# A change to a kernel

A Trainium2 kernel in raw Bass. Each change is traced through the code before it is run; then its result is given, and at the end why.

## The inputs

From the reference program:

~~~python
D_MODEL = 1024
BATCH = 1
SEQ = 512
DEPTH = 2
N_MIXERS = 2
HEAD_DIM = 64
A_Q_HEADS = 12
A_KV_HEADS = 4
A_GROUP = A_Q_HEADS // A_KV_HEADS
WINDOW = 128
BLOCK = 128
SPAN = BLOCK + 2 * WINDOW
B_HEADS = 12
GRID_W = 64
NB_ROWS_MAX = 8
NB_COLS = 16
MEM_HEADS = 4
MEM_LEN = 256
N_BUCKETS = 32
MAX_DISTANCE = 128
D_FF = -(-8 * D_MODEL // (3 * 256)) * 256
RMS_EPS = 1e-6
A_IN = (A_Q_HEADS + 2 * A_KV_HEADS + MEM_HEADS) * HEAD_DIM
B_IN = (3 * B_HEADS + MEM_HEADS) * HEAD_DIM
MIX_WIDTH = (A_Q_HEADS + MEM_HEADS) * HEAD_DIM
NEG = -1e30
DEPTH_2 = 1
DIL_GROUPS = ((128, 1), (512, 4), (2048, 16))
DIL_HEADS_PER_GROUP = 4
N_DIL_HEADS = DIL_HEADS_PER_GROUP * len(DIL_GROUPS)
N_SB_HEADS = 8
DIL_WIDTH = N_DIL_HEADS * HEAD_DIM
DIL_OUT_WIDTH = DIL_HEADS_PER_GROUP * HEAD_DIM
SB_WIDTH = N_SB_HEADS * HEAD_DIM
D_FF_2 = 4 * D_MODEL
NEG_INF = -1e30
IN_COLS = 3 * DIL_WIDTH + 3 * SB_WIDTH + 2 * D_MODEL
_drawn_inputs = setup_inputs
def setup_inputs(seed=0):
    out = dict(first_inputs(seed))
    for name, value in second_inputs(seed + 1).items():
        if name != "x":
            out[name + "_2"] = value
    return out
def setup_inputs(seed=0):
    import zlib
    import numpy as np
    out = dict(_drawn_inputs(seed))
    spreads = {}
    factors = {'sink_a': 8.0,
     'norm_mix_g_2': 8.0,
     'b_gate_2': 8.0,
     'norm_mlp_g_2': 5.097,
     'norm_final_g_2': 2.895}
    for name, (base, spread) in spreads.items():
        noise = np.random.default_rng([zlib.crc32(name.encode()), seed]).standard_normal(out[name].shape)
        drawn = base * np.exp(spread * noise) if base else spread * noise
        out[name] = __import__('jax').numpy.asarray(drawn.astype(out[name].dtype))
    for name, factor in factors.items():
        out[name] = (out[name] * factor).astype(out[name].dtype)
    return out
~~~

## The kernel

This version passes the check below. Parts that the changes do not touch are left out, as marked.

~~~python
import math
from contextlib import ExitStack
import numpy as np
import concourse.bass as bass
from concourse import mybir
P = 128
D = 1024
S = 512
DC = D // P
HD = 64
MEM = 256
FF = 2816
# ... lines 13 to 23 left out
    def __init__(self, tiles, width=S, stair=False):
        self.tiles, self.width, self.stair = tiles, width, stair
    def after(self, k):
        return self.tiles[k][-1][0] + 1
def program(nc, t, out):
# ... lines 29 to 66 left out
    with ExitStack() as ctx:
        at = [(nc.sbuf_base + 31) // 32 * 32]
# ... lines 69 to 85 left out
        K = 1024
# ... lines 87 to 89 left out
        q_buf = place("q_buf", [P, DC, S], F32, low)
# ... lines 91 to 98 left out
        pt_short = place("pt_short", [P, 4, S], F32, low + 28 * K)
# ... lines 100 to 123 left out
        sb_ql = place("sb_ql", [P, 2, S], F32R, at[0])
# ... lines 125 to 129 left out
        pts_short = [pt_short[:, i, :] for i in range(4)]
        sq_sum = place("sq_sum", [P, S])
        rstd = place("rstd", [P, S])
        rstd_mem = place("rstd_mem", [P, MEM])
        col = place("col", [P, 8])
        col_mem = place("col_mem", [P, 2])
        sb_qk = place("sb_qk", [P, 4, S], F32, at[0])
        mk = place("mk", [P, 2, 2, MEM])
# ... lines 138 to 143 left out
        zero_bias = place("zero_bias", [P, MEM])
# ... lines 145 to 148 left out
        sums = place("sums", [P, 4, 2, 4])
# ... lines 150 to 155 left out
        assert at[0] <= nc.sbuf_usable_end, at[0]
        ps = [ctx.enter_context(nc.psum_tensor(f"bank{i}", [P, 512], F32)) for i in range(8)]
# ... lines 158 to 175 left out
        s_ready, s_masked, p_exp = sem("s_ready"), sem("s_masked"), sem("p_exp")
        den_done, rden_done, p_ready = sem("den_done"), sem("rden_done"), sem("p_ready")
        t_ready, pt_copied, pv_done = sem("t_ready"), sem("pt_copied"), sem("pv_done")
        o_hi_done, o_ready = sem("o_hi_done"), sem("o_ready")
# ... lines 180 to 186 left out
        def reordered(layer, dst, src):
            if layer == 0:
                return dst.rearrange("p (q r) -> p r q", q=GRID), src.rearrange("p (r q) -> p r q", q=GRID)
            return dst.rearrange("p (r q) -> p q r", q=GRID), src.rearrange("p (q r) -> p q r", q=GRID)
# ... lines 191 to 194 left out
        def classed(dst, src):
            return dst.rearrange("p (r j) -> p j r", r=4), src.rearrange("p (j r) -> p j r", r=4)
        def unclassed(dst, src):
            return dst.rearrange("p (j r) -> p r j", r=4), src.rearrange("p (r j) -> p r j", r=4)
        def bank_in(phase, i):
            if phase == 2 and i == 7:
                return ps[6]
            return ps[(i + 4) % 8] if phase == 1 else ps[i]
# ... lines 203 to 210 left out
            return ps[new + k] if k < 4 else ps[old + k - 3] if k < 7 else ps[new + (k - 7) % 4]
        def bank_before(st, k):
            if not st.stair or k >= 11:
                return k - 4
            return k - 7
        class Step:
            def __init__(self, pair, pair_no, qtile, pieces, vs, biased, blocks=None, key_rows=None):
                self.pair, self.pair_no, self.qtile, self.pieces, self.vs = pair, pair_no, qtile, pieces, vs
# ... lines 219 to 231 stand in the diff
            steps = []
# ... lines 233 to 239 stand in the diff
                    steps.append(Step(6 + c, 6 + c, i, [both], vs, False))
            return steps
        def window_steps():
            steps = []
            for c in range(6):
# ... lines 245 to 261 stand in the diff
        def grid_steps():
            steps = []
            spans = [(0, 192, 256, ((0, P), (64, P)), (0, 1), (slice(0, 64), slice(0, P))),
                     (64, 256, 0, ((0, P), (P, P)), (1, 2), (slice(0, P), slice(0, P))),
                     (192, 256, 0, ((0, P), (P, P)), (2, 3), (slice(0, P), slice(0, P))),
                     (320, 192, 448, ((0, P), (64, P)), (3, 0), (slice(0, P), slice(64, P)))]
            for c in range(6):
# ... lines 269 to 275 stand in the diff
            return steps + mem_steps(1)
        def dilated_steps():
            steps = []
            for p in range(2):
                for i in range(4):
                    near, own = P * min(i + 1, 2), 32 * (i + 1)
                    width, b0 = near + 2 * own, (0, 192, 576, 1024)[i]
                    lo_t = max(0, i - 1)
                    blocks = [(first, P) for first in range(0, near, P)] + [(near, own), (near + own, own)]
                    both, vs = [], []
                    for half in range(2):
                        r_ = rows(half)
                        scores = [(slice(0, P), 0, near, q_buf[r_, p, P * i:P * i + P],
                                   k2_buf[r_, p, P * lo_t:P * lo_t + near])]
                        of = [v_buf[:, kt, P * p + 64 * half:P * p + 64 * half + 64] for kt in range(lo_t, i + 1)]
                        n = len(of)
                        for g in (1, 2):
                            c = 2 * g + p
                            for r in range(4):
                                cols = slice(32 * r, 32 * r + 32)
                                scores.append((cols, near + own * (g - 1), own,
                                               q_buf[r_, c, P * r + 32 * i:P * r + 32 * i + 32],
                                               k2_buf[r_, c, P * r:P * r + own]))
# ... lines 299 to 305 stand in the diff
        attention = [window_steps(), grid_steps(), dilated_steps()]
        pt_bufs = [pts_short, pts_short, pts_dil]
        S_LAG_T, S_LAG_V = 2, 3
        def prob_of(phase, s, half):
            return probs_short[2 * (s % 3) + half]
        def pt_of(phase, s, half):
            return pt_bufs[phase][2 * (s % 2) + half]
        STICK = {0: (0, 0, 0), 1: (1, 0, 512), 3: (1, 384, 896), 2: (2, 0, 1024)}
# ... lines 314 to 316 left out
        def _(sp):
# ... lines 318 to 322 left out
            def load_x(part):
                cs = slice(2 * part, 2 * part + 2)
# ... lines 325 to 348 left out
        def _(pool):
            nc.gpsimd.memset(ones[:, :], 1.0).then_inc(ones_set, 1)
            nc.gpsimd.memset(raw[:, 1, :P], -1.0).then_inc(consts_set, 1)
            nc.gpsimd.memset(zero_bias[:, :], 0.0).then_inc(consts_set, 1)
# ... lines 353 to 363 left out
            def sum_kept(n, kept, width):
                pool.wait_ge(sq_summed, n)
                for c in range(1, DC):
                    pool.wait_ge(sq_done, DC * n + c + 1)
                    first = kept[:, 0, :] if c == 1 else sq_sum[:, :width]
                    if c > 1:
                        pool.wait_ge(sq_pooled, stat_count(n) + c - 1)
                    nc.gpsimd.tensor_tensor(sq_sum[:, :width], first, kept[:, c, :], ALU.add).then_inc(sq_pooled, 1)
# ... lines 372 to 376 left out
            sum_kept(1, sq_mem, MEM)
            pool.wait_ge(table_out, 16)
            pool.wait_ge(consts_in, 64)
            masked = [0]
            loads = [0, 0, 0, 0]
            def biases(phase):
                before = masked[0]
                through = []
                for st in attention[phase]:
                    masked[0] += 2 * len(st.pieces)
                    if st.biased and st.last:
                        through.append(masked[0])
                ring = 1 if phase == 2 else 2
                for pair in range(len(through)):
                    if pair >= ring or before:
                        pool.wait_ge(s_masked, through[pair - ring] if pair >= ring else before)
                    for half in range(2):
                        h, slot = 2 * pair + half, 2 * (pair % ring) + half
# ... lines 395 to 406 left out
                    if phase == 1:
                        for half in range(2):
# ... lines 409 to 411 left out
                            for dst, src in ((slice(256, 448), slice(64, 256)), (slice(448, 640), slice(0, 192)),
                                             (slice(0, 256), slice(0, 256))):
                                if dst.start == 0:
                                    pool.wait_ge(bias_set, 24 + 3 * (2 * pair + half) + 2)
                                nc.gpsimd.tensor_tensor(bias_grid[:, slot, dst], table_of[:, src],
                                                        grid_masks[:, dst], ALU.add).then_inc(bias_set, 1)
# ... lines 418 to 432 left out
        def _(act):
# ... lines 434 to 450 left out
            def values(groups, read):
                for g, us in enumerate(groups):
# ... lines 453 to 463 left out
            def lead(c, src, dst, gain):
                nc.scalar.activation(dst, src, ACT.Copy, scale=gains[:, gain + c:gain + c + 1]).then_inc(h_hi_done, 1)
            def statistic(n, dst, acc, width=S):
# ... lines 467 to 471 left out
                nc.scalar.activation(dst[:, :width], acc[:, :width], ACT.Ln, bias=eps[:, 0:1],
                                     scale=1.0 / D).then_inc(ln_done, 1)
                act.wait_ge(ln_done, n + 1)
                nc.scalar.activation(dst[:, :width], dst[:, :width], ACT.Exp, scale=-0.5).then_inc(rstd_done, 1)
            def turn_x(layer, c):
                dst, src = reordered(layer, x_moved[:, c, :], xT[:, c, :])
                nc.scalar.copy(dst, src).then_inc(x_turned, 1)
            def read_f(n, f, at_, gain, turned_layer=None):
                def read(k, acc, done):
                    act.wait_ge(unit_done, done)
                    square_streamed(n, k, acc[:, :])
                    if k < 4:
                        nc.scalar.activation(f[:, at_ + k, :], acc[:, :], ACT.Copy,
                                             scale=gains[:, gain + k:gain + k + 1]).then_inc(acc_read_act, 1)
                    if turned_layer is not None and k < 4:
# ... lines 487 to 489 left out
            def leads(n, gain, split):
                for c in range(DC):
                    act.wait_ge(x_ready, n_x[0] - DC + c + 1)
                    lead(c, xT[:, c, :], h_hi[:, c, :], gain)
# ... lines 494 to 499 left out
            def columns(k_at, dst, n):
                def read(k, acc, done):
                    if k == k_at:
                        cols[0] += 1
                        act.wait_ge(col_ready, cols[0])
                        nc.scalar.activation(dst[:, :n], ps[4 * ((side[0] + 1) % 2)][:, :n], ACT.Copy).then_inc(col_read, 1)
                return read
            cols = [0]
            def logs_and_exps():
                act.preload_act_table_set("natural_log_exp_and_others")
# ... lines 510 to 515 stand in the diff
                    act.wait_ge(t_ready, turned[0] + 1)
                    nc.scalar.activation(buf[:, :w], bank_in(phase, 4 + turned[0] % 2)[:, :w],
                                         ACT.Copy).then_inc(pt_copied, 1)
                    turned[0] += 1
            def exps(phase, s, st):
                m = len(st.pieces)
                for half in range(2):
                    act.wait_ge(s_masked, masked[0] + 2 * m - 1 + half)
                    top = low_stat[:, s % 4, half, m - 1:m]
                    for k, both in enumerate(st.pieces):
                        p = both[half]
                        part = prob_of(phase, s, half)[:, p["at"]:p["at"] + p["width"]]
                        nc.scalar.activation(part, part, ACT.Exp, bias=top, scale=-1.0,
                                             accum_out=sums[:, s % 4, half, k:k + 1]).then_inc(p_exp, 1)
                masked[0] += 2 * m
            def copy_output(phase, d, steps, o_hi):
                if not steps[d].last:
                    return
                act.wait_ge(pv_done, pv[0] + d + 1)
                dst, src = o_hi[:, steps[d].pair, :], bank_in(phase, 6 + steps[d].pair_no % 2)[:, :]
                if phase == 2:
                    dst, src = unclassed(dst, src)
                nc.scalar.copy(dst, src).then_inc(o_hi_done, 1)
            def softmax(phase, o_hi, beside=None):
                steps = attention[phase]
                n = len(steps)
                for s in range(n + S_LAG_V):
                    if phase < 2:
# ... lines 544 to 547 left out
                        if 0 <= s - S_LAG_V < n:
                            copy_output(phase, s - S_LAG_V, steps, o_hi)
                    else:
# ... lines 551 to 554 left out
                        if 0 <= s - S_LAG_V < n:
                            copy_output(phase, s - S_LAG_V, steps, o_hi)
# ... lines 557 to 559 left out
            masked, turned, pv = [0], [0], [0]
            logs_and_exps()
            act.wait_ge(gains_in, 16)
            for c in range(DC):
                if c % 2 == 0:
                    act.wait_ge(x_in[c // 2], 16)
                lead(c, xT[:, c, :], h_hi[:, c, :], G_MIX_PRE)
# ... lines 567 to 578 left out
            for c in range(DC):
                lead(c, memT[:, c, :], mh_hi[:, c, :], G_MEM)
                nc.scalar.activation(sq_mem[:, c, :], memT[:, c, :], ACT.Square).then_inc(sq_done, 1)
            def mem_values(layer):
                def read(g, accs):
                    for kt in range(2):
                        nc.scalar.activation(mv[:, layer, kt, :], accs[kt][:, :256], ACT.Copy,
                                             scale=col_mem[:, kt:kt + 1]).then_inc(acc_read_act, 1)
                return read
            def read_values(g, accs, at_=0):
                for kt in range(4):
                    nc.scalar.activation(v_buf[:, kt, 256 * g:256 * g + 256], accs[kt][:, :256], ACT.Copy,
                                         scale=col[:, at_ + kt:at_ + kt + 1]).then_inc(acc_read_act, 1)
            def read_dilated_values(g, accs):
                read_values(g, accs, 4 if g else 0)
            def read_shifted_values(g, accs):
                for kt in range(4):
                    for half in range(2):
                        tile, to = (kt + half, 1 - half) if 0 < kt + half < 4 else (0, half)
                        nc.scalar.activation(v_buf[rows(to), tile, 256 * g:256 * g + 256], accs[kt][rows(half), :256],
                                             ACT.Copy, scale=col[rows(half), kt:kt + 1]).then_inc(acc_read_act, 1)
            def read_gate(k, acc, done):
                p, pair = k // 2 % 2, k // 2
# ... lines 602 to 604 left out
                else:
                    act.wait_ge(prod_done, n_prod[0] + pair + 1)
                    nc.scalar.copy(a_hi[:, pair, :], raw[:, p, :]).then_inc(a_hi_done, 1)
            for layer in range(2):
                if layer == 0:
                    turned_read = columns(9, col, 4)
                    def read_first(k, acc, done):
                        if k == 8:
                            statistic(1, rstd_mem, ps[4], MEM)
# ... lines 614 to 616 left out
                        if k == 9:
                            cols[0] += 1
                            nc.scalar.activation(col_mem[:, :], ps[4][:, 8:10], ACT.Copy).then_inc(col_read, 1)
# ... lines 620 to 666 left out
            def read_value_tiles(g, us):
                for kt in range(4):
# ... lines 669 to 672 left out
                    nc.scalar.activation(v_buf[:, kt, 256 * g:256 * g + 256], ps[4 * g + kt][:, :256], ACT.Copy,
                                         scale=col[:, kt:kt + 1]).then_inc(acc_read_act, 1)
# ... lines 675 to 688 left out
            for s in range(N_SB + 2):
                if s + 1 < N_SB:
                    round_qk(s + 1)
                if s < N_SB:
# ... lines 693 to 699 left out
                    nc.scalar.activation(L, L, ACT.Exp, scale=-1.0).then_inc(e_done, 1)
                    act.wait_ge(e_done, s + 1)
                    for c, w in STICK_BANKS:
                        nc.scalar.activation(L[:, c:c + w], L[:, c:c + w], ACT.Ln, bias=1.0).then_inc(l_done, 1)
                    hi_to(gates_sb.after(s) + 2)
                if s % 2 and s >= 3:
                    pair = (s - 3) // 2
                    act.wait_ge(pv_done, pv[0] + pair + 1)
                    nc.scalar.copy(o2_hi[:, 2 + pair, :], ps[6][:, :]).then_inc(o_hi_done, 1)
# ... lines 709 to 717 left out
            def sigmoid(gate, of, q):
                nc.scalar.activation(gate, gate, ACT.Sigmoid,
                                     bias=gains[:, G_BIAS + 8 * of + q:G_BIAS + 8 * of + q + 1]).then_inc(act_done, 1)
# ... lines 721 to 733 left out
            def read_x(k, acc, done):
                act.wait_ge(x_ready, n_x[0] + k + 1)
                lead(k, xT[:, k, :], h_hi[:, k, :], G_MLP2)
# ... lines 737 to 758 left out
        def _(dve):
            ahead, side = [0], [0]
            n_h, n_prod, n_a, n_dve, n_silu, n_td, n_x = [0], [0], [0], [0], [0], [0], [0]
            def lo_to(u):
                while ahead[0] <= min(u, N_UNITS - 1):
                    v = ahead[0]
                    dve.wait_ge(w_hi_done, v + 1)
                    nc.vector.tensor_tensor(slot(w_lo, v), slot(w_raw, v), slot(w_hi, v).bitcast(F32),
                                            ALU.subtract).then_inc(w_split, 1)
# ... lines 768 to 781 left out
            def trail(c, src, dst_hi, dst_lo, gain):
                dve.wait_ge(h_hi_done, n_h[0] + c + 1)
                nc.vector.scalar_tensor_tensor(dst_lo, src, gains[:, gain + c:gain + c + 1], dst_hi.bitcast(F32),
                                               ALU.mult, ALU.subtract).then_inc(h_ready, 1)
            def add_normed(n, f, at_, f_side, post, pre, turned_layer=None):
# ... lines 787 to 790 left out
                def scale(c):
# ... lines 792 to 798 left out
                def add(c):
                    dve.wait_ge(t_done, n_td[0] + c + 1)
                    x_old = xT[:, c, :]
                    if turned_layer is not None:
# ... lines 803 to 806 left out
                scale(0)
                add(0)
                for c in range(DC):
                    if c + 1 < DC:
                        scale(c + 1)
# ... lines 812 to 816 left out
            def read_qk(q_tiles, dst):
                def read(k, acc, done):
                    dve.wait_ge(unit_done, done)
                    scale = HD ** -0.5 if k in q_tiles else 1.0
                    nc.vector.scalar_tensor_tensor(dst(k), acc[:, :], scale, rstd[:, :], ALU.mult,
                                                   ALU.mult).then_inc(acc_read_dve, 1)
                return read
# ... lines 824 to 834 stand in the diff
                                    if phase == 1:
                                        dve.wait_ge(bias_set, 24 + 3 * (2 * st.pair_no + half + 1))
                                    else:
                                        slot, loads = bias_load(phase, st.pair_no, half)
                                        dve.wait_ge(bias_in[slot], 16 * loads)
                                        if phase == 0:
                                            dve.wait_ge(bias_set, 2 * (2 * st.pair_no + half + 1))
                                dve.wait_ge(s_ready, masked[0] + 1)
                                if k:
                                    dve.wait_ge(s_masked, masked[0] - 1)
# ... lines 845 to 854 stand in the diff
                        expd[0] += 2 * m
                        dve.wait_ge(p_exp, expd[0])
                        total = sums[:, i, :, 0]
                        if m > 1:
                            nc.vector.tensor_reduce(den[:, i, :], sums[:, i, :, :m], axis=AX.X, op=ALU.add).then_inc(den_done, 1)
                            dens[0] += 1
                            dve.wait_ge(den_done, dens[0])
                            total = den[:, i, :]
                        nc.vector.reciprocal(rden[:, i, :], total).then_inc(rden_done, 1)
                        rdens[0] += 1
                        dve.wait_ge(rden_done, rdens[0])
# ... lines 866 to 887 stand in the diff
            for c in range(DC):
                trail(c, xT[:, c, :], h_hi[:, c, :], h_lo[:, c, :], G_MIX_PRE)
                if c < 3:
                    lo_to(c)
            n_h[0] += DC
            lo_to(7)
            dve.wait_ge(table_mm, 1)
# ... lines 895 to 897 left out
            for dst, src in ((neg_tri, raw[:, 0, :P]), (unseen, raw[:, 0, P:2 * P]), (neg_ones, raw[:, 1, :P])):
                nc.vector.tensor_copy(dst[:, :], src).then_inc(masks_rounded, 1)
# ... lines 900 to 902 left out
            def read_proj_a(k, acc, done):
                if k == 0:
                    dve.wait_ge(rstd_done, 1)
                if 6 <= k < 8:
                    dve.wait_ge(unit_done, done)
                    for kv in range(2):
                        for half in range(2):
                            nc.vector.tensor_tensor(k_buf[rows(half), 2 * (k - 6) + kv, :], acc[rows(kv), :],
                                                    rstd[rows(kv), :], ALU.mult).then_inc(acc_read_dve, 1)
                else:
                    read_qk(range(10), lambda k: q_buf[:, k if k < 6 else k - 2, :])(k, acc, done)
            def read_proj_b(k, acc, done):
                if k == 0:
                    dve.wait_ge(rstd_done, 6)
                read_qk((0, 1, 2, 3, 4, 5, 12, 13),
                        lambda k: k_buf[:, k - 6, :] if 6 <= k < 12 else q_buf[:, k if k < 6 else k - 6, :])(k, acc, done)
            def read_mem_k(layer):
                def read(k, acc, done):
                    dve.wait_ge(unit_done, done)
                    dve.wait_ge(rstd_done, 2)
                    nc.vector.tensor_tensor(mk[:, layer, k, :], acc[:, :MEM], rstd_mem[:, :],
                                            ALU.mult).then_inc(acc_read_dve, 1)
                return read
            def read_gate_up(k, acc, done):
                p, pair = k // 2 % 2, k // 2
                dve.wait_ge(unit_done, done)
                dst, of = reordered(layer, (act_out, raw)[k % 2][:, p, :], acc[:, :])
                nc.vector.tensor_tensor(dst, of, reordered(layer, raw[:, p, :], rstd[:, :])[1],
                                        ALU.mult).then_inc(acc_read_dve, 1)
                if k % 2:
                    dve.wait_ge(acc_read_dve, n_dve[0] + k + 1)
                    dve.wait_ge(act_done, n_silu[0] + pair + 1)
                    nc.vector.tensor_tensor(raw[:, p, :], raw[:, p, :], act_out[:, p, :], ALU.mult).then_inc(prod_done, 1)
                    dve.wait_ge(a_hi_done, n_a[0] + pair + 1)
                    nc.vector.tensor_tensor(a_lo[:, pair, :], raw[:, p, :], a_hi[:, pair, :].bitcast(F32),
                                            ALU.subtract).then_inc(a_ready, 1)
# ... lines 939 to 970 left out
            def read_dilated(k, acc, done):
                dve.wait_ge(unit_done, done)
                dst, src, root = q_buf[:, k, :] if k < 6 else k2_buf[:, k - 6, :], acc[:, :], rstd[:, :]
                scale = HD ** -0.5 if k < 6 else 1.0
                def write(of, part, roots):
                    nc.vector.scalar_tensor_tensor(of, part, scale, roots, ALU.mult, ALU.mult).then_inc(acc_read_dve, 1)
                if k < 2:
                    for i in range(4):
                        tile = slice(P * i, P * i + P)
                        root_i = classed(dst[:, tile], root[:, tile])[1]
                        write(*classed(dst[:, tile], src[:, tile]), root_i)
                elif k in (6, 7):
                    write(dst, src, root)
# ... lines 984 to 995 left out
            def remainders(h):
                c, own, other = h // 2, rows(h % 2), rows(1 - h % 2)
                dve.wait_ge(sb_hi, 3 * h + 1)
                nc.vector.tensor_tensor(sb_ks[other, h % 2, :], sb_k[c][own, :], sb_ks[own, h % 2, :].bitcast(F32),
                                        ALU.subtract).then_inc(sb_lo, 1)
                dve.wait_ge(sb_hi, 3 * h + 2)
                nc.vector.tensor_tensor(sb_ql[own, h % 2, :], sb_q[c][own, :], sb_qs[own, h % 2, :].bitcast(F32),
                                        ALU.subtract).then_inc(sb_lo, 1)
# ... lines 1004 to 1006 left out
            for s in range(N_SB + 2):
                if s + 1 < N_SB:
                    remainders(s + 1)
                if s < N_SB:
# ... lines 1011 to 1020 left out
                    nc.vector.tensor_tensor(L_lo[:, :], L, L_hi[:, :].bitcast(F32), ALU.subtract).then_inc(l_ready, 1)
                if s % 2 and s >= 3:
                    pair = (s - 3) // 2
                    o_count[0] += 1
                    dve.wait_ge(o_hi_done, o_count[0])
                    nc.vector.tensor_tensor(o2_lo[:, 2 + pair, :], ps[6][:, :], o2_hi[:, 2 + pair, :].bitcast(F32),
                                            ALU.subtract).then_inc(o_ready, 1)
# ... lines 1028 to 1032 left out
            def read_gates(k, acc, done):
# ... lines 1034 to 1041 left out
                if j == 2:
# ... lines 1043 to 1045 left out
                    nc.vector.tensor_tensor(a_lo[:, q, :], raw[:, 0, :], a_hi[:, q, :].bitcast(F32),
                                            ALU.subtract).then_inc(a_ready, 1)
# ... lines 1048 to 1058 left out
            def read_squared(k, acc, done):
# ... lines 1060 to 1065 left out
                nc.vector.tensor_tensor(a_lo[:, k, :], raw[:, k % 2, :], a_hi[:, k, :].bitcast(F32),
                                        ALU.subtract).then_inc(a_ready, 1)
# ... lines 1068 to 1080 left out
        def _(pe):
# ... lines 1082 to 1085 left out
            mm = nc.tensor.matmul
# ... lines 1087 to 1115 left out
            def dense(st, rhs, reads, wait_rhs=lambda chunk: None, hooks={}):
                begin_side()
                seen = 0
                for k, i, c in chunk_order(st):
# ... lines 1120 to 1133 left out
                    mm(acc, w1, hi, start=start, stop=False)
                    mm(acc, w1, lo, start=False, stop=False)
                    last = mm(acc, w2, hi, start=False, stop=end)
                    if c == m - 1:
                        last.then_inc(unit_done, 1)
                    if (k, chunk) in hooks:
                        hooks[k, chunk]()
            def tile_part(st, k, rhs, chunks, counted):
# ... lines 1142 to 1146 left out
                for c in chunks:
                    hi, lo = rhs(c)
                    cols = slice(P * c, P * c + P)
                    w1, w2 = w_hi[:, u % 4, cols], w_lo[:, u % 4, cols]
                    mm(ps[7][:, :], w1, hi, start=c == 0, stop=False)
                    mm(ps[7][:, :], w1, lo, start=False, stop=False)
                    last = mm(ps[7][:, :], w2, hi, start=False, stop=c == DC - 1)
                if chunks[-1] == DC - 1:
                    last.then_inc(unit_done, 1)
            def reads_of(sem_, base, counts=None):
                return lambda k: (sem_, base + (k + 1 if counts is None else sum(counts[:k + 1])))
            def value_tile(us, base, hi, lo, kt):
                keys = slice(P * kt, P * kt + P)
                for half, u in enumerate(us):
                    if kt == 0:
                        pe.wait_ge(w_split, u + 1)
                    for c in range(4):
                        cols = slice(256 * c, 256 * c + 256)
                        w1, w2 = w_hi[:, u % 4, cols], w_lo[:, u % 4, cols]
                        a1, a2 = hi[:, 4 * half + c, keys], lo[:, 4 * half + c, keys]
                        acc = ps[base + kt][:, :256]
                        mm(acc, a1, w1, start=half == 0 and c == 0, stop=False)
                        mm(acc, a1, w2, start=False, stop=False)
                        last = mm(acc, a2, w1, start=False, stop=half == 1 and c == 3)
                    if kt == 3:
                        last.then_inc(unit_done, 1)
                    elif half:
                        last.then_inc(v_ready, 1)
            def values(groups, hi, lo, tiles, reads=1):
                for g, us in enumerate(groups):
                    begin_side()
                    for half, u in enumerate(us):
                        pe.wait_ge(w_split, u + 1)
                        for c in range(4):
                            cols = slice(256 * c, 256 * c + 256)
                            w1, w2 = w_hi[:, u % 4, cols], w_lo[:, u % 4, cols]
                            for kt in range(tiles):
                                keys = slice(P * kt, P * kt + P)
                                a1, a2 = hi[:, 4 * half + c, keys], lo[:, 4 * half + c, keys]
                                acc = ps[4 * (side[0] % 2) + kt][:, :256]
                                mm(acc, a1, w1, start=half == 0 and c == 0, stop=False)
                                mm(acc, a1, w2, start=False, stop=False)
                                last = mm(acc, a2, w1, start=False, stop=half == 1 and c == 3)
                        last.then_inc(unit_done, 1)
                    end_side(act=reads * tiles)
            def add_seven(n, acc):
                def add():
# ... lines 1194 to 1196 left out
                    mm(acc[:, :], ones[:, :], sq_sum[:, :], start=True, stop=False)
                return add
            def add_last(n, acc):
                pe.wait_ge(sq_done, DC * (n + 1))
                mm(acc[:, :], ones[:, :], sq[:, 1, :], start=False, stop=True).then_inc(sq_summed, 1)
                n_norm[0] += 1
            def add_all(n, acc, width=S):
                def add():
# ... lines 1205 to 1207 left out
                    mm(acc[:, :width], ones[:, :], sq_sum[:, :width], start=True, stop=True).then_inc(sq_summed, 1)
                    n_norm[0] += 1
                return add
            def turn_rms(n, src, tiles, acc, first=0, classes=False):
                def turn():
                    pe.wait_ge(rstd_done, n + 1)
                    for r in range(4 if classes else 0):
                        mm(acc[:, 4 + r:5 + r], by_class(src[:, :])[:, r, :], ident[:, 0:1], start=True, stop=True)
                    for kt in range(tiles):
                        last = mm(acc[:, first + kt:first + kt + 1], src[:, P * kt:P * kt + P], ident[:, 0:1],
                                  start=True, stop=True)
                    last.then_inc(col_ready, 1)
                    n_col[0] += 1
                return turn
            def wait_h(c):
                pe.wait_ge(h_ready, n_h[0] - DC + c + 1)
            def wait_a(n):
                def wait(c):
                    if c >= n - 2:
                        pe.wait_ge(a_ready, n_a[0] - n + c + 1)
                return wait
            def softmax(phase, beside=None, rhs=None, after=None):
# ... lines 1230 to 1235 stand in the diff
                            for half in range(2):
                                if scored[0] + half >= 4:
                                    pe.wait_ge(s_masked, scored[0] + half - 3)
                            n_s = len(both[0]["scores"])
                            for x in range(n_s):
                                for half, p in enumerate(both):
# ... lines 1242 to 1253 stand in the diff
                            wait_reads((n_act[0], 0, 0))
                        tile_part(beside, s, rhs, range(4), n_dve[0])
                    if after and s == n + 2:
                        value_tile(after, 0, h_hi, h_lo, 3)
# ... lines 1258 to 1264 stand in the diff
                            pe.wait_ge(o_ready, heads[0] + st.pair_no - banks + 1)
                        n_v = len(st.vs[0])
                        for x in range(n_v):
                            for half in range(2):
                                v, keys, block, of = st.vs[half][x]
                                out_ = bank_in(phase, 6 + st.pair_no % 2)[rows(half), :]
                                turned_p = pt_of(phase, d, half)[keys, P * block:P * block + P]
                                if phase < 2:
# ... lines 1273 to 1279 left out
                                last = mm(out_, v, turned_p, start=x == 0, stop=x == n_v - 1,
                                          skip_group_check=phase == 2)
                        last.then_inc(pv_done, 1)
                    if beside and s < len(beside.tiles):
                        tile_part(beside, s, rhs, range(4, DC), n_dve[0])
                    if after and s in (n, n + 1):
                        pe.wait_ge(s_masked, scored[0])
                        for kt in ((0, 1), (2,))[s - n]:
                            value_tile(after, 0, h_hi, h_lo, kt)
                    d = s - S_LAG_T
                    if d == 0:
                        wait_reads((n_act[0], 0, 0))
                    if 0 <= d < n:
                        for half in range(2):
                            ready[0] += 1
# ... lines 1295 to 1307 stand in the diff
                pe.wait_ge(table_in, 48)
                mm(ps[4][:N_HEADS, :], table[:, :], one_hot[:, :], start=True, stop=True).then_inc(table_mm, 1)
            def add_first():
                pe.wait_ge(ones_set, 1)
                pe.wait_ge(table_set, 1)
                add_all(0, ps[4])()
            def h(c):
# ... lines 1315 to 1319 left out
            for layer in range(2):
# ... lines 1321 to 1330 left out
                if layer == 0:
                    hooks = {(3, 0): turn_table, (5, 2): add_first, (8, 3): add_all(1, ps[old], MEM), (9, 3): turn_both}
# ... lines 1333 to 1335 left out
                end_side(dve=sum(counts), lent=sum(counts[:7]))
# ... lines 1337 to 1348 left out
                for inner in range(2):
                    n = 2 + 4 * layer + 2 * inner
                    new, old = 4 * (side[0] % 2), 4 * ((side[0] + 1) % 2)
                    last = (DC - 1, (4, 14)[inner])
                    if inner == 0:
                        def wait_o(c):
                            if c >= DC - 2:
                                pe.wait_ge(o_ready, heads[0] - DC + c + 1)
                        dense(w_out[layer], h, reads_of(acc_read_act, n_act[0]), wait_o,
                              {last: add_seven(n, ps[old + 3])})
                    else:
                        dense(down[layer], a, reads_of(acc_read_act, n_act[0]), wait_a(FC),
                              {last: add_seven(n, ps[old + 3])})
# ... lines 1362 to 1382 left out
            for kt in range(4):
                if kt == 0:
                    pe.wait_ge(pt_copied, copied[0])
                if kt == 2:
                    pe.wait_ge(o_ready, heads[0])
# ... lines 1388 to 1392 left out
            def stick_values(pair):
                pe.wait_ge(a_exp, 6 * pair + 6)
                if pair:
                    pe.wait_ge(o_ready, heads[0] + pair)
                for kt in range(4):
                    src = STICK[kt][2]
                    for half in range(2):
                        A, e = (prob[:, 2, :], pt1[:, :])[half], 2 * pair + half
                        last = mm(ps[6][rows(half), P * kt:], v_buf[:, kt, 64 * e:64 * e + 64],
                                  A[:, src:src + S - P * kt], start=kt == 0, stop=kt == 3, skip_group_check=True)
                last.then_inc(pv_done, 1)
            pe.wait_ge(masks_rounded, 4)
            for s in range(N_SB + 1):
                if s < N_SB:
# ... lines 1407 to 1412 left out
                    for b, kts in enumerate(((0,), (1, 3), (2,))):
                        for kt in kts:
                            _, col, _ = STICK[kt]
                            keys, acc = slice(P * kt, P * kt + P), z[b][:, col:col + S - P * kt]
# ... lines 1417 to 1424 left out
                        last = mm(of, ident_r[:, :], seen, start=False, stop=False, skip_group_check=True)
                        last.then_inc(z_ready, 1)
# ... lines 1427 to 1432 left out
                if 0 <= e < N_SB:
                    z = [ps[3 * (e % 2) + b] for b in range(3)]
                    pe.wait_ge(l_ready, e + 1)
                    for b, kts in enumerate(((0,), (1, 3), (2,))):
                        for kt in kts:
                            _, col, at_ = STICK[kt]
                            for part in (L_hi, L_lo):
                                last = mm(z[b][:, col:col + S - P * kt], neg_tri[:, :], part[:, at_:at_ + S - P * kt],
                                          start=False, stop=kt == 3, skip_group_check=True)
                            for later in range(kt + 1, 4):
# ... lines 1443 to 1445 left out
                                for part in (L_hi, L_lo):
                                    last = mm(z[b][:, first:first + w], neg_ones[:, :], part[:, src:src + w],
                                              start=False, stop=later == 3 and part is L_lo, skip_group_check=True)
                        last.then_inc(c_ready, 1)
# ... lines 1450 to 1457 left out
            dense(gates, h, reads_of(acc_read_dve, n_dve[0]),
                  hooks={(0, DC - 1): last_pair, (1, 1): lambda: pe.wait_ge(o_ready, heads[0])})
# ... lines 1460 to 1469 left out
            for hf in range(2):
# ... lines 1471 to 1474 left out
                last = side[0]
# ... lines 1476 to 1489 left out
def _constants():
# ... lines 1491 to 1493 left out
    for q0, k0, keys in ((16, 8, 32), (0, 0, 24), (48, 40, 24)):
# ... lines 1495 to 1498 left out
    row = np.arange(P)[:, None]
    token, step = 4 * (row % 32) + row // 32, row % 32
    alibi = np.empty((4, P, 1536), np.float32)
    for head in range(4):
        at = 0
# ... lines 1504 to 1591 left out
~~~

## The check

Each version is built for the chip and then run in the instruction-level simulator with its race detector on. The run must end, and the outputs must be finite and agree with the reference within bounds. A version can fail by a data race, a semaphore race, a deadlock, NaN or inf, wrong values, a read of memory that it has not written, or a refusal by the build. The simulator fills memory that was never written with NaN and refuses most reads of bytes that still belong to an earlier tile.

## Change 1, to the kernel above

~~~diff
--- before.py
+++ after.py
@@ -219,13 +219,15 @@
                 self.biased = biased
                 self.first, self.last = qtile == 0, qtile == 3
                 self.width = sum(both[0]["width"] for both in pieces)
+                self.copies = 2
                 self.blocks = blocks or [(first, P) for first in range(0, pieces[0][0]["keys"], P)]
                 key_rows = key_rows or [slice(0, P)] * len(vs[0])
                 self.vs = [[v if type(v) is tuple else (v, key_rows[x], x, slice(0, P)) for x, v in enumerate(of)]
                            for of in vs]
                 for p in pieces[0]:
                     if "scores" not in p:
-                        p["scores"] = [(slice(0, P), p["first_key"], p["keys"], p["q"], p["k"])]
+                        self.copies = 1 if len(self.blocks) == 2 else 2
+                        p["scores"] = [(slice(0, P), p["col"] + p["first_key"], p["keys"], p["q"], p["k"])]
         def rows(half):
             return slice(64 * half, 64 * half + 64)
         def mem_steps(layer):
@@ -233,7 +235,7 @@
             for c in range(2):
                 for i in range(4):
                     both = [dict(q=q_buf[rows(half), 6 + c, P * i:P * i + P], k=mk[rows(half), layer, c, :],
-                                 bias=zero_bias[:, :], width=MEM, keys=MEM, first_key=0, sink=None, at=0)
+                                 bias=zero_bias[:, :], width=MEM, keys=MEM, first_key=0, col=0, at=0)
                             for half in range(2)]
                     vs = [[mv[:, layer, kt, P * c + 64 * half:P * c + 64 * half + 64] for kt in range(2)]
                           for half in range(2)]
@@ -245,17 +247,14 @@
                 for i in range(4):
                     lo_t, hi_t = max(0, i - 1), min(3, i + 1)
                     keys = P * (hi_t - lo_t + 1)
-                    if hi_t == i + 1:
-                        b0, first_key, sink = 1 + P * (lo_t - i + 1), 0, keys
-                    else:
-                        b0, first_key, sink = 0, 1, 0
+                    b0, first_key = (1 + P, 0) if i == 0 else (0, 1)
                     both, vs = [], []
                     for half in range(2):
                         kv, slot = (2 * c + half) // 3, 2 * (c % 2) + half
                         both.append(dict(q=q_buf[rows(half), c, P * i:P * i + P],
                                          k=k_buf[rows(half), kv, P * lo_t:P * lo_t + keys],
                                          bias=bias_window[:, slot, b0:b0 + keys + 1], width=keys + 1, keys=keys,
-                                         first_key=first_key, sink=sink, at=0))
+                                         first_key=first_key, col=b0, at=0))
                         vs.append([v_buf[:, kt, 64 * kv:64 * kv + 64] for kt in range(lo_t, hi_t + 1)])
                     steps.append(Step(c, c, i, [both], vs, True))
             return steps + mem_steps(0)
@@ -269,7 +268,7 @@
                 for i, (k0, keys, b0, blocks, tiles, key_rows) in enumerate(spans):
                     both = [dict(q=q_buf[rows(half), c, P * i:P * i + P], k=k_buf[rows(half), c, k0:k0 + keys],
                                  bias=bias_grid[:, 2 * (c % 2) + half, b0:b0 + keys], width=keys, keys=keys,
-                                 first_key=0, sink=None, at=0) for half in range(2)]
+                                 first_key=0, col=0, at=0) for half in range(2)]
                     vs = [[v_buf[part, kt, P * c + 64 * half:P * c + 64 * half + 64]
                            for kt, part in zip(tiles, key_rows)] for half in range(2)]
                     steps.append(Step(c, c, i, [both], vs, True, blocks, key_rows))
@@ -299,7 +298,7 @@
                                 of.append((v_buf[0:own, r, P * c + 64 * half:P * c + 64 * half + 64],
                                            slice(0, own), n + g - 1, cols))
                         both.append(dict(scores=scores, bias=bias_dil[half][:, b0:b0 + width], width=width,
-                                         keys=width, first_key=0, sink=None, at=0))
+                                         keys=width, first_key=0, col=0, at=0))
                         vs.append(of)
                     steps.append(Step(p, p, i, [both], vs, True, blocks))
             return steps
@@ -510,6 +509,13 @@
             def copy_turned(phase, d, steps):
                 if d >= 2:
                     act.wait_ge(pv_done, pv[0] + d - 1)
+                if steps[d].copies == 1:
+                    both = pt_short[:, 2 * (d % 2):2 * (d % 2) + 2, :2 * P]
+                    act.wait_ge(t_ready, turned[0] + 1)
+                    nc.scalar.activation(both, bank_in(phase, 4 + turned[0] % 2)[:, :].rearrange("p (h q) -> p h q", h=2),
+                                         ACT.Copy).then_inc(pt_copied, 1)
+                    turned[0] += 1
+                    return
                 for half in range(2):
                     buf = pt_of(phase, d, half)
                     w = P * len(steps[d].blocks)
@@ -824,11 +830,23 @@
             def softmax(phase, o_hi, o_lo, beside=None, read=None):
                 steps = attention[phase]
                 n = len(steps)
+                def output_remainder(d):
+                    if not (0 <= d < n and steps[d].last):
+                        return
+                    st = steps[d]
+                    o_count[0] += 1
+                    dve.wait_ge(o_hi_done, o_count[0])
+                    dst, src = o_lo[:, st.pair, :], bank_in(phase, 6 + st.pair_no % 2)[:, :]
+                    lead = o_hi[:, st.pair, :].bitcast(F32)
+                    if phase == 2:
+                        lead = unclassed(lead, src)[0]
+                        dst, src = unclassed(dst, src)
+                    nc.vector.tensor_tensor(dst, src, lead, ALU.subtract).then_inc(o_ready, 1)
                 for s in range(n + S_LAG_V):
                     if s < n:
                         st = steps[s]
                         if s >= 3:
-                            dve.wait_ge(t_ready, turned[0] + sum(2 * len(x.pieces) for x in steps[:s - 2]))
+                            dve.wait_ge(t_ready, turned[0] + sum(x.copies for x in steps[:s - 2]))
                         for k, both in enumerate(st.pieces):
                             for half, p in enumerate(both):
                                 if k == 0 and st.first and st.biased:
@@ -845,10 +863,12 @@
                                 start = low_stat[:, s % 4, half, k - 1:k] if k else BIG
                                 nc.vector.tensor_tensor_reduce(
                                     out=prob_of(phase, s, half)[:, p["at"]:p["at"] + p["width"]],
-                                    in0=bank_in(phase, masked[0] % 4)[:, :p["width"]], in1=p["bias"], scale=-1.0,
+                                    in0=bank_in(phase, masked[0] % 4)[:, p["col"]:p["col"] + p["width"]], in1=p["bias"], scale=-1.0,
                                     scalar=start, op0=ALU.add, op1=ALU.min,
                                     accum_out=low_stat[:, s % 4, half, k:k + 1]).then_inc(s_masked, 1)
                                 masked[0] += 1
+                    if phase < 2:
+                        output_remainder(s - S_LAG_V - 1)
                     d = s - 1
                     if 0 <= d < n:
                         m, i = len(steps[d].pieces), d % 4
@@ -866,22 +886,15 @@
                         for half in range(2):
                             part = prob_of(phase, d, half)[:, :steps[d].width]
                             nc.vector.tensor_scalar(part, part, rden[:, i, half:half + 1], None, ALU.mult).then_inc(p_ready, 1)
-                    d = s - S_LAG_V
-                    if 0 <= d < n and steps[d].last:
-                        st = steps[d]
-                        o_count[0] += 1
-                        dve.wait_ge(o_hi_done, o_count[0])
-                        dst, src = o_lo[:, st.pair, :], bank_in(phase, 6 + st.pair_no % 2)[:, :]
-                        lead = o_hi[:, st.pair, :].bitcast(F32)
-                        if phase == 2:
-                            lead = unclassed(lead, src)[0]
-                            dst, src = unclassed(dst, src)
-                        nc.vector.tensor_tensor(dst, src, lead, ALU.subtract).then_inc(o_ready, 1)
+                    if phase == 2:
+                        output_remainder(s - S_LAG_V)
                     if beside and s < len(beside.tiles) + 1:
                         lo_to(beside.tiles[0][0][0] + s + 3)
                     if beside and s < len(beside.tiles):
                         read(s, ps[7], beside.after(s))
-                turned[0] += sum(2 * len(x.pieces) for x in steps)
+                if phase < 2:
+                    output_remainder(n - 1)
+                turned[0] += sum(x.copies for x in steps)
             masked, expd, dens, rdens, o_count, turned = [0], [0], [0], [0], [0], [0]
             def bias_load(phase, pair, half):
                 return (2 * (pair % 2) + half, pair // 2 + 1) if phase == 0 else (half, 6 + pair + 1)
@@ -1230,6 +1243,10 @@
                 wait_reads((freed[-2][0], n_dve[0], n_x[0]))
                 steps = attention[phase]
                 n = len(steps)
+                for bank in range(4 if phase == 0 else 0):
+                    for c in (0, 385):
+                        mm(bank_in(0, bank)[:, c:c + 1], q_buf[rows(0), 0, :P], zero_bias[rows(0), 0:1], start=True,
+                           stop=True)
                 for s in range(n + S_LAG_V):
                     if s < n:
                         for both in steps[s].pieces:
@@ -1242,12 +1259,8 @@
                                     of, first, w, q, k = p["scores"][x]
                                     last = mm(bank_in(phase, (scored[0] + half) % 4)[of, first:first + w], q, k,
                                               start=True, stop=True)
-                                    if x == n_s - 1 and p["sink"] is None:
+                                    if x == n_s - 1:
                                         last.then_inc(s_ready, 1)
-                            for half, p in enumerate(both):
-                                if p["sink"] is not None:
-                                    mm(bank_in(phase, (scored[0] + half) % 4)[:, p["sink"]:p["sink"] + 1], p["q"],
-                                       zero_bias[rows(half), 0:1], start=True, stop=True).then_inc(s_ready, 1)
                             scored[0] += 2
                     if beside and s < len(beside.tiles):
                         if s == 0:
@@ -1258,7 +1271,7 @@
                     d = s - S_LAG_V
                     if 0 <= d < n:
                         st = steps[d]
-                        copied[0] += 2 * len(st.pieces)
+                        copied[0] += st.copies
                         pe.wait_ge(pt_copied, copied[0])
                         banks = 1 if phase == 2 else 2
                         if st.first and st.pair_no >= banks:
@@ -1295,13 +1308,15 @@
                             pe.wait_ge(p_ready, ready[0])
                             if turned[0] >= 2:
                                 pe.wait_ge(pt_copied, turned[0] - 1)
+                            one, base = steps[d].copies == 1, 2 * P * half if steps[d].copies == 1 else 0
                             at_ = steps[d].pieces[0][half]["first_key"]
                             for kt, (first, w) in enumerate(steps[d].blocks):
-                                last = nc.tensor.transpose(bank_in(phase, 4 + turned[0] % 2)[:w, P * kt:P * kt + P],
+                                last = nc.tensor.transpose(bank_in(phase, 4 + turned[0] % 2)[:w, base + P * kt:base + P * kt + P],
                                                            prob_of(phase, d, half)[:, at_ + first:at_ + first + w],
                                                            ident[:, :])
-                            last.then_inc(t_ready, 1)
-                            turned[0] += 1
+                            if half or not one:
+                                last.then_inc(t_ready, 1)
+                                turned[0] += 1
                 heads[0] += steps[-1].pair_no + 1
             scored, ready, turned, copied, heads = [0], [0], [0], [0], [0]
             def turn_table():
~~~

### Trace

1. The diff, hunk by hunk.
 - `Step`: new `copies`; the score column becomes `p["col"] + p["first_key"]`.
 - `mem_steps`, grid and dilated: `sink=None` becomes `col=0`.
 - Window: `b0, first_key` is (129, 0) for i=0 and (0, 1) otherwise, with `col=b0`.
 - `copy_turned`: one ScalarE copy of a whole bank into two `pt_short` slots when `copies == 1`.
 - DVE softmax: the `t_ready` count uses `copies`; `in0` starts at `p["col"]`; the output remainder moves one step later in phases 0 and 1, with a tail call.
 - PE softmax: eight zero matmuls write columns 0 and 385 of banks 0-3 in phase 0; the per-step sink matmul goes, and `s_ready` rides on the last score matmul; `copied` uses `copies`; the transposes of both halves share a bank.

2. Window columns.
 - i=0: keys=256, scores at 129..384, read `[129:386]`, sink at 385.
 - i=1 and i=2: keys=384, scores at 1..384, read `[0:385]`, sink at 0.
 - i=3: keys=256, scores at 1..256, read `[0:257]`, sink at 0.
 Every column read is either a score or one of the two zero columns, and 386 is below the bank's 512.

3. Does any score overwrite a zero column before its last use? Even steps use banks 0 and 1, odd steps 2 and 3. Window scores lie in 1..384, so columns 0 and 385 survive all 24 window steps. The memory steps write 0..255, including column 0, but `return steps + mem_steps(0)` puts them last, and they have no sink. Later window tiles issue `start=True` in the same bank. The Trainium skill's PSUM page says that clears bits over the bank, not data, so the zeros remain readable. No accumulating matmul follows on those columns within these steps.

4. Bias alignment. For i=1 the old bias slice was `[1:386]`, with keys on 1..384 and the sink on 385; the new slice `[0:385]` keeps keys on 1..384 and puts the sink on column 0, which the old i=3 case used as its sink. i=0 keeps b0=129 and i=3 keeps b0=0. In `prob`, keys begin at `first_key`, and the transpose reads from `at_ = first_key`: 0 for i=0, 1 for the others. The probabilities match their keys.

5. The added matmuls: lhsT is `q_buf[rows(0), 0, :P]`, rhs is `zero_bias[rows(0), 0:1]`, both on 64 partitions starting at 0; the output is [128,1] in PSUM. This is the operand form of the removed sink matmul. Are the operands written? `q_buf` is written by DVE under `acc_read_dve`, and `wait_reads((freed[-2][0], n_dve[0], n_x[0]))` stands directly before. For `zero_bias`, the removed first sink matmul came after that wait with only score matmuls between and no further wait at scored=0, so no covering wait has been skipped. Its memset is early on Pool; the lines setting PE's earlier waits are only partly printed.

6. Banks 2 and 3 are now written before step 0 rather than at step 1. Did a wait sit between? Step 1 has scored=2, so `scored[0] + half >= 4` is false. The only possible wait between is the `beside` one at s=0. `beside` uses `ps[7]`, which phase 0 uses for odd output pairs, while `if phase == 2 and i == 7: return ps[6]` frees it in phase 2. Thus `beside` belongs to phase 2. The wait that frees banks 0 and 1 frees the same four-bank side, while `n_act` guards the transpose banks at d=0. The bodies of `begin_side` and `wait_reads` are left out; nothing printed opposes this.

7. Does `s_ready` still cover the zeros? The last score matmul of each half increments it. The skill's TensorE page says MATMULs start and complete in program order, so the zero matmuls and the scores have landed. Each half gets exactly one increment, as before. Rewrites of a bank still wait on `s_masked`.

8. Counts of copies. `self.blocks` exists before the loop that tests it. Window i=0 and 3: 2 blocks, copies 1. Window i=1 and 2: 3 blocks, copies 2. Grid and memory: 1. Dilated has `scores` in its dicts, so it stays 2. Phase 0 totals 6·6+8=44; phase 1 totals 24+8=32. PE `turned`, ACT `turned`, DVE `turned` and PE `copied` all advance by these amounts.

9. Trips of the transposes in phase 0.
 - d=0: half 0 fills columns 0..255 of bank 4, half 1 columns 256..511; one `t_ready` and turned becomes 1.
 - d=1: half 0 to bank 5 (turned=1), half 1 to bank 4 (turned=2), which waits `pt_copied >= 1`, the copy of d=0.
 - d=3: starts at turned=5, bank 5, waits `pt_copied >= 4`, covering copy 3 on the same bank.
 - Last step, d=31: turned=43, bank 5, waits 42, covering copy 41.
 Half 1 repeats the same satisfied wait. The increment on half 1's last transpose follows half 0's on one in-order engine.

10. The merged copy: source [P,512] viewed as [P,2,256]; destination `pt_short[:, 2*(d%2):2*(d%2)+2, :256]`. `pts_short[i]` is `pt_short[:, i, :]`, so `pt_of(phase, d, half)` finds block 0 at 0..127 and block 1 at 128..255 of its slot. All 512 source columns are written on all 128 rows, since each block has w=128; the grid's second block (64,P) ends at 192. ScalarE may read PSUM and write SBUF. Reuse is held by `act.wait_ge(pv_done, pv[0] + d - 1)`, which means step d-2 is finished. PE then waits `copied`, raised by one. This closes.

11. DVE reuse of `prob`: s=3 waits for `copies` of steps[:1], so step 0 is transposed and slot 0 may be overwritten. At s=4 the sum is 1+2=3: both halves of step 1 are through. This closes.

12. Can the delayed remainder deadlock? For d=3 it now runs at DVE iteration 7, after masking step 7 and before normalising step 6. It waits for ACT's copy at its iteration 6, which needs PE's values of step 3 at iteration 6. That needs transposes up to step 3 and their copies, with normalisation done by DVE iteration 4. ACT's other work near iteration 6 concerns steps already masked. Its exact order is left out, but DVE has masked through 7 and normalised through 5. PE needs `o_ready` for pair p-2 at its iteration 4p+3; DVE supplies it at 4p-1. No cycle.

13. Is every remainder made once? In phases 0 and 1, s runs to n+2, so d reaches n-2, and `output_remainder(n - 1)` finishes. Phase 2 keeps s-3 in the old place, before `beside`. In phases 0 and 1 the output bank is rewritten by pair+2 only after `o_ready`; DVE waits `o_hi_done`, so ACT's read of that bank is over. Consumers wait for the same `o_ready` counts, `heads` unchanged.

14. Weighing. The riskiest new access is the DVE read of a zero column written many steps before; it is closed by scores staying within 1..384 and by `start=True` leaving data alone. The early write to banks 2 and 3 rests on the side-wide wait and is the remaining doubt, a small one. The counters agree on all engines. The forecast is a pass.

Verdict before the run: it passes the check (chance of passing: 90 in 100).

### Result

The version failed with a data race.

~~~text
PsumBankConflict: PSUM bank conflict (core 0): PE WRITE(bank1) and the earlier PE WRITE(bank1) both use PSUM bank 1, partitions 0-31, and nothing orders them: the earlier instruction is PE instruction #541 and engine PE is only synchronized with PE instructions through #489. PSUM collision: two Tensor Engine matmuls from different row tiles (stationary operands at SBUF partitions 0 and 64, tiling mode 64x128) write the same PSUM bank quadrant (partitions 0-127 and 0-127) without ordering. The PE array runs different row tiles of one tiling mode concurrently; on trn2 this is NRT error 1004 (PSUM_COLLISION) at 4 or more fp32 columns per matmul and silently wrong sums at 1-2 columns.
Prior Instruction I-6740 :  PE Matmult out=[dt.float32@bank1_set+385:[[512, 128], [1, 1]]] in=[dt.float32@zero_bias_104_set:[[256, 64], [1, 1]], dt.float32@q_buf_59_set:[[4096, 64], [1, 128]]] start_tensor_calc=True stop_tensor_calc=True tile_size=(64, 128) tile_position=(0, 0) 
Current Instruction I-6746 :  PE Matmult out=[dt.float32@bank1_set+129:[[512, 128], [1, 256]]] in=[dt.float32@k_buf_60_set+196608:[[3072, 64], [1, 256]], dt.float32@q_buf_59_set+262144:[[4096, 64], [1, 128]]] start_tensor_calc=True stop_tensor_calc=True tile_size=(64, 128) tile_position=(64, 0)  update:S[s_ready]++1
~~~

## Trying a fix

The message names two PE writes to bank1. The earlier, I-6740, writes column 385 from `zero_bias` and `q_buf` at partition 0, tile position (0, 0); the current one, I-6746, writes 256 scores from column 129 with operands at partition 64, position (64, 0). The added loop uses `rows(0)` for all four banks. Scores go to bank `(scored[0] + half) % 4`, and `scored[0]` is even, so banks 1 and 3 always take half 1, on partitions 64 to 127. Nothing makes PE wait between the two row tiles, and disjoint columns do not separate them. The removed sink matmul used each half's own rows. A repair can match row tile to bank in both operands, `rows(bank % 2)`, which mends bank 3 too; a wait would need a new semaphore count.

~~~diff
--- before.py
+++ after.py
@@ -1246,5 +1246,5 @@
                 for bank in range(4 if phase == 0 else 0):
                     for c in (0, 385):
-                        mm(bank_in(0, bank)[:, c:c + 1], q_buf[rows(0), 0, :P], zero_bias[rows(0), 0:1], start=True,
+                        mm(bank_in(0, bank)[:, c:c + 1], q_buf[rows(bank % 2), 0, :P], zero_bias[rows(bank % 2), 0:1], start=True,
                            stop=True)
                 for s in range(n + S_LAG_V):
~~~

Banks 0 and 2 now receive 64-row writes only from partitions 0 to 63, banks 1 and 3 only from 64 to 127, through all of phase 0. Queue order then suffices within each bank. The product stays zero and no count changes. The shared transpose banks use full 128-row operands, so the same slip is absent there. The remaining risk is a later fault hidden by this early stop, likely in the delayed remainder or in left-out waits; it looks small. Chance of passing: 88 in 100.

The patched version passed the check.

The pass confirms that matching both operands' rows to the bank removes the collision and lets the run end with right values; the patched version was not run on a chip. The patch cures the fault: each score bank's zeros and scores now share a row tile, so queue order serves. It adds no wait and gives up no part of the change. The printed lines show no other place to mend.

## Why change 1 failed

The rule is in the Trainium skill's PSUM page: different row tiles must not write one PSUM bank and quadrant at the same time, and software has to keep them apart. Before the change, the sink matmul took `p["q"]` and thus shared its scores' row tile. A chip is exposed too: the page reports error 1004 at four or more fp32 columns per matmul and silently wrong sums at one or two. Here one matmul writes one column and the other 256.

The trace in hindsight. Step 5 went wrong. It noted "64 partitions starting at 0" and accepted "the operand form of the removed sink matmul", without asking which half that form belonged to. Comparing the start partition with the half that uses each bank would have shown the mismatch.

Step 7 used program order of MATMULs to conclude that the zeros had landed; that order does not license two row tiles in one bank. The message says that the PE array runs different row tiles of one tiling mode concurrently. Step 6 asked about the waits that free banks 2 and 3, not about the row tile of the scores that follow. Step 14 ranked a stale column as the main risk. The patched version leaves the column, count and copy lines alone, and it passed.

To carry over. When a matmul on fewer than 128 partitions is moved or hoisted, compare the start partition of its stationary operand with that of every unordered matmul writing the same PSUM bank and quadrant, even in disjoint columns.
